# A change to a kernel

A Trainium2 kernel in Tile. Each change is traced through the code before it is run; then its result is given, and at the end why.

## The inputs

From the reference program:

~~~python
D_MODEL = 1024
BATCH = 1
SEQ = 512
DEPTH = 2
CHUNK = 64
N_META = 16
N_A_LAYERS = DEPTH // 2
N_B_LAYERS = DEPTH - N_A_LAYERS
D_RNN = 3 * D_MODEL // 2
N_LRU_BLOCKS = 16
LRU_BLOCK = D_RNN // N_LRU_BLOCKS
LRU_C = 8.0
CONV_A_WIDTH = 4
N_FOX_HEADS = 16
FOX_HEAD_DIM = D_MODEL // N_FOX_HEADS
Q_BLOCK = 128
D_FF = ((8 * D_MODEL // 3 + 255) // 256) * 256
CONV_F_WIDTH = 3
DN_ALPHA = (2 * DEPTH) ** 0.25
DN_BETA = (8 * DEPTH) ** -0.25
LN_EPS = 1e-5
SSD_D_INNER = D_MODEL
SSD_HEADDIM = 64
SSD_HEADS = SSD_D_INNER // SSD_HEADDIM
SSD_GROUPS = 2
SSD_STATE = 128
SSD_CONV = 5
SSD_CHUNK = 128
MLSTM_D = D_MODEL
MLSTM_HEADS = 8
MLSTM_HEADDIM = MLSTM_D // MLSTM_HEADS
MLSTM_CHUNK = 128
GLA_HEADS = 4
GLA_DK = D_MODEL // 2
GLA_DV = D_MODEL
GLA_HEAD_DK = GLA_DK // GLA_HEADS
GLA_HEAD_DV = GLA_DV // GLA_HEADS
GLA_RANK = 16
GLA_TAU = 16.0
GLA_CHUNK = 64
FFN_DIM = 11 * D_MODEL // 4
FFN_CONV = 3
NORM_EPS = 1e-6
SSD_XBC = SSD_D_INNER + 2 * SSD_GROUPS * SSD_STATE
def setup_inputs(seed=0):
    out = dict(first_inputs(seed))
    for name, value in second_inputs(seed + 1).items():
        if name != "x":
            out[name + "_2"] = value
    return out
def setup_inputs(seed=0):
    import zlib
    import numpy as np
    out = dict(_drawn_inputs(seed))
    spreads = {}
    factors = {'a_b_r': 25.186, 'a_b_i': 8.0, 'ab_ig_bias_2': 8.0}
    for name, (base, spread) in spreads.items():
        noise = np.random.default_rng([zlib.crc32(name.encode()), seed]).standard_normal(out[name].shape)
        drawn = base * np.exp(spread * noise) if base else spread * noise
        out[name] = jnp.asarray(drawn.astype(out[name].dtype))
    for name, factor in factors.items():
        out[name] = (out[name] * factor).astype(out[name].dtype)
    return out
~~~

## The kernel

This version passes the check below. Parts that the changes do not touch are left out, as marked.

~~~python
from contextlib import ExitStack, nullcontext
import numpy as np
import concourse.bass as bass
import concourse.tile as tile
from concourse import mybir
F32 = mybir.dt.float32
F32R = mybir.dt.float32r
I32 = mybir.dt.int32
AF = mybir.ActivationFunctionType
ALU = mybir.AluOpType
PSUM = bass.MemoryType.PSUM
T1 = 528
T2 = 512
SPL = 272
OFF = 512 - SPL
# ... lines 16 to 30 left out
ROW = {}
_o = 0
for _n, _c in (("fb", 16), ("dtb", 32), ("alog", 32), ("dsk", 16), ("igb", 16), ("fgb", 16)):
    ROW[_n] = _o
    _o += _c
NROW = _o
CST = {}
_o = 0
for _n, _c in (("ident", 128), ("up", 128), ("lo", 128), ("one", 128), ("mf", 128), ("mb", 128),
               ("last", 128), ("first", 128), ("oh_s", 32), ("oh_m", 16), ("oh_q", 2), ("oh_c", 16), ("bd", 256)):
    CST[_n] = _o
    _o += _c
NCST = _o
def const_array():
    c = np.zeros((128, NCST), np.float32)
    p = np.arange(128)[:, None]
    f = np.arange(128)[None, :]
    def put(n, a):
        c[:, CST[n]:CST[n] + a.shape[1]] = a
    put("ident", (p == f) * 1.0)
    put("up", (p <= f) * 1.0)
    put("lo", (p >= f) * 1.0)
    put("one", np.ones((128, 128)))
    put("mf", np.where(f >= p, 0.0, NEG))
    put("mb", np.where(f <= p, 0.0, NEG))
    put("last", (p == 127) * np.ones((1, 128)))
    put("first", (p == 0) * np.ones((1, 128)))
    put("oh_s", ((p < 64) & (p % 32 == np.arange(32)[None, :])) * 1.0)
    j = np.arange(16)[None, :]
    put("oh_m", (p % 64 == (j // 8) * 32 + j % 8) * 1.0)
    put("oh_q", ((p < 64) & (p % 32 == np.arange(2)[None, :])) * 1.0)
    put("oh_c", ((p < 64) & (p % 32 == j)) * 1.0)
    return c
def slabs_of(kt):
    out, k = [], 0
    while k < kt:
        n = min(4, kt - k)
        out.append((k, k + n))
        k += n
    return out
class Stream:
# ... lines 72 to 76 left out
    def add(self, key, ap):
        self.items.append((key, ap))
    def pump(self):
        nc = self.B.nc
        lim = min(len(self.items), self.pos + self.ahead, self.live + self.nhl)
        while True:
            while self.dma_n < min(len(self.items), self.prep_n + self.nraw):
                ap = self.items[self.dma_n][1]
                t = self.raw.tile([128, 512], F32, tag="wr", name="wr", bufs=self.nraw)
                n = ap.shape[1]
                nc.sync.dma_start(out=t[:ap.shape[0], :n], in_=ap)
                self.raws[self.dma_n] = (t, n, ap.shape[0])
# ... lines 89 to 92 left out
            h = self.hl.tile([128, 512], F32R, tag="wh", name="wh", bufs=self.nhl)
            l = self.hl.tile([128, 512], F32R, tag="wl", name="wl", bufs=self.nhl)
# ... lines 95 to 98 left out
    def get(self, key):
        i = self.pos
        assert self.items[i][0] == key, (self.items[i][0], key)
        self.pos += 1
        self.pump()
        while self.prep_n <= i:
            raise RuntimeError("slab not there: %r" % (key,))
        h, l = self.done.pop(i)
        return i, h, l
    def release(self, i):
        self.gone.add(i)
        while self.live in self.gone:
            self.gone.remove(self.live)
            self.live += 1
        self.pump()
class Build:
# ... lines 115 to 121 left out
    def row(self, name, n):
        return self.ROWS[:, ROW[name]:ROW[name] + n]
# ... lines 124 to 127 left out
    def bank(self, b, n=512):
        return self.ps[:, b * 512:b * 512 + n]
# ... lines 130 to 132 left out
        mm = self.nc.tensor.matmul
        mm(out, wh, xl, start=start, stop=False)
        mm(out, wh, xh, start=False, stop=False)
        mm(out, wl, xh, start=False, stop=stop)
    def add_fm(self, name, mts, kt, head=0):
        ap = self.a[name]
        mts = list(mts)
        for si, (k0, k1) in enumerate(slabs_of(kt)):
            for m in mts[:head]:
                self.ws.add((name, m, si), ap[m, :, k0 * 128:k1 * 128])
        for m in mts[head:]:
            for si, (k0, k1) in enumerate(slabs_of(kt)):
                self.ws.add((name, m, si), ap[m, :, k0 * 128:k1 * 128])
    def tile_fm(self, base, slabs, kt, x, ranges, hook=None, free=False):
        mm = self.nc.tensor.matmul
        for si, (k0, k1) in enumerate(slabs_of(kt)):
            _, wh, wl = slabs[si]
            for k in range(k0, k1):
# ... lines 151 to 153 left out
                xh, xl = x(k)
# ... lines 155 to 160 left out
    def proj(self, name, mts, kt, x, R, evac, bases, one=None, head=0, tail=0, tail_evac=None,
             hooks=None, pre=()):
        hooks = hooks or {}
        nm = len(mts)
        nb = len(bases)
# ... lines 166 to 173 left out
        def mm1(base, sl, k, xh, xl, r, last):
            mm = self.nc.tensor.matmul
            _, wh, wl = sl[k // 4]
# ... lines 177 to 183 left out
        if head:
# ... lines 185 to 190 left out
            for k in range(kt):
                if ("h", k) in hooks:
                    hooks["h", k]()
                xh, xl = x(k)
# ... lines 195 to 198 left out
            for k in range(kt):
                xh, xl = x(k)
# ... lines 201 to 241 left out
    def proj_gen(self, name, m, kt, x, R, base, evac):
        mm = self.nc.tensor.matmul
        sl = [self.ws.get((name, m, si)) for si in range(len(slabs_of(kt)))]
        for half, (t0, t1) in enumerate(R):
            o = self.ps[:, base + t0:base + t1]
            for k in range(kt):
                _, wh, wl = sl[k // 4]
                c = slice(k % 4 * 128, k % 4 * 128 + 128)
                xh, xl = x(k)
# ... lines 251 to 260 left out
    def tile_gen(self, name, m, kt, x, R, base, evac):
        sl = {}
        for k in range(kt):
            if k % 4 == 0:
                sl = self.ws.get((name, m, k // 4))
            i, wh, wl = sl
            c = slice(k % 4 * 128, k % 4 * 128 + 128)
            xh, xl = x(k)
# ... lines 269 to 278 left out
    def setup(self, ctx):
        tc, nc = self.tc, self.nc
        base = ctx.enter_context(tc.tile_pool(name="base", bufs=1))
# ... lines 282 to 285 left out
        self.ps = psp.tile([128, 4096], F32, name="ps")
        self.P = base.tile([128, NPAR], F32, name="par")
        self.ROWS = base.tile([128, NROW], F32, name="rows")
        self.IDENT = base.tile([128, 128], F32, name="IDENT")
# ... lines 290 to 297 left out
        self.RC = base.tile([128, 4], F32, name="RC")
        self.RH = base.tile([128, 4], F32, name="RH")
        self.ws = Stream(self, wraw, whl, 3, 8)
# ... lines 301 to 309 left out
    def x(self, k):
        return self.xH[:, k], self.xL[:, k]
# ... lines 312 to 319 left out
    def dump_x(self, dst, T):
        nc = self.nc
        with self.tc.tile_pool(name="dmx", bufs=1) as p:
# ... lines 323 to 339 left out
        t0, t1 = L.R[0][0], L.R[1][1]
# ... lines 341 to 355 left out
        t0, t1 = r
# ... lines 357 to 373 left out
        base = banks
        for (t0, t1) in L.R:
            nc.tensor.matmul(self.ps[:, base + t0:base + t1], L.MC, L.S1[:, t0:t1], start=True, stop=True)
        t0, t1 = L.R[0][0], L.R[1][1]
# ... lines 378 to 386 left out
        t0, t1 = L.R[half]
# ... lines 388 to 393 left out
        ve = self.nc.vector
# ... lines 395 to 411 left out
    def ln_stat(self, L, half, b0=6, b1=7):
        nc = self.nc
        t0, t1 = L.R[half]
        n = t1 - t0
        bl = self.tok_blocks(t0, t1)
        nb = len(bl)
        cb = b0 * 512
        s1 = L.S1d if L.nce < 6 else L.y[:, 6]
        mm = nc.tensor.matmul
        one = self.MEAN[:, 0:1]
# ... lines 422 to 440 left out
        rp, mp = self.ps[:, b1 * 512:b1 * 512 + n], self.ps[:, cb + 32:cb + 32 + n]
# ... lines 442 to 449 left out
        t0, t1 = L.R[half]
# ... lines 451 to 453 left out
        nc.scalar.activation(y, y, AF.Identity, bias=self.par(L.b[0], L.b[1] + k), scale=self.par(L.g[0], L.g[1] + k))
        nc.scalar.activation(self.xH[:, k, t0:t1], y, AF.Copy)
        self.sub(self.xL[:, k, t0:t1], y, self.xH[:, k, t0:t1])
    def softplus(self, pool, x, n, name, out=None, neg=False):
        nc = self.nc
        z = pool.tile([128, n], F32, name=name + "z")
        s = pool.tile([128, n], F32, name=name + "s")
        q = pool.tile([128, n], F32, name=name + "q")
        o = out if out is not None else pool.tile([128, n], F32, name=name + "o")
        nc.scalar.activation(z, x, AF.Abs)
        nc.scalar.activation(z, z, AF.Exp, scale=-1.0)
        nc.vector.tensor_scalar(s, z, 2.0, 1.0, ALU.add, ALU.mult)
        nc.vector.reciprocal(out=s, in_=s)
        nc.vector.tensor_tensor(s, s, z, ALU.mult)
        nc.vector.tensor_tensor(z, s, s, ALU.mult)
        nc.vector.tensor_scalar(q, z, 1.0 / 17, 1.0 / 15, ALU.mult, ALU.add)
        for c in (13, 11, 9, 7, 5, 3):
            nc.vector.tensor_tensor(q, q, z, ALU.mult)
            nc.vector.tensor_scalar(q, q, 1.0, 1.0 / c, ALU.mult, ALU.add)
        nc.vector.tensor_tensor(q, q, z, ALU.mult)
        nc.vector.tensor_scalar(q, q, 2.0, 2.0, ALU.mult, ALU.add)
        nc.vector.tensor_tensor(q, q, s, ALU.mult)
        nc.scalar.activation(z, x, AF.Relu, scale=-1.0 if neg else 1.0)
        nc.vector.tensor_tensor(o, q, z, ALU.add)
        return o
# ... lines 479 to 487 left out
    def rec(self):
        nc, tc = self.nc, self.tc
        T = T1
        R = [(0, SPL), (SPL, T1)]
# ... lines 492 to 500 left out
        sp = self.softplus(pool, self.par("lam", 0, 12), 12, "sp", neg=True)
# ... lines 502 to 504 left out
        def tl(name, bufs, dt=F32):
            return pool.tile([128, T], dt, tag=name, name=name, bufs=bufs)
# ... lines 507 to 509 left out
        for g in range(4):
            rr, rH, rL = {}, {}, {}
            def evac_rec(m, base):
                i = m - 12 - 3 * g
                ti = m - 12
                acc = rr[i] = tl("rr", 3)
# ... lines 516 to 523 left out
            for o in range(3):
                ti = 3 * g + o
                for w in ("awr", "awi"):
# ... lines 527 to 529 left out
                    for q, (n, i) in enumerate(ps):
                        _, wh, wl = sl[w][n // 4]
# ... lines 532 to 569 left out
    def load_cst(self, pool, names, rnames):
        nc = self.nc
        self.cs, self.csr = {}, {}
        w = {n: (NCST if i + 1 == len(CST) else list(CST.values())[i + 1]) - CST[n] for i, n in enumerate(CST)}
        for n in dict.fromkeys(list(names) + list(rnames)):
            t = pool.tile([128, w[n]], F32, name="c_" + n)
            nc.sync.dma_start(out=t, in_=self.a["cst"][:, CST[n]:CST[n] + w[n]])
            self.cs[n] = t
        for n in rnames:
            t = pool.tile([128, w[n]], F32R, name="r_" + n)
            nc.scalar.activation(t, self.cs[n], AF.Copy)
            self.csr[n] = t
    def add_tm(self, name, n, kt):
        for h in (range(n) if isinstance(n, int) else n):
            for k in range(kt):
                self.ws.add((name, h, k), self.a[name][h, :, k * 512:(k + 1) * 512])
    def proj_tm(self, name, h, kt, x, blocks, banks, evac, ncol=512, kmap=None):
        nc = self.nc
        mm = nc.tensor.matmul
        for k in range(kt):
            i, wh, wl = self.ws.get((name, h, k))
            xh, xl = x(k)
            for j, (t0, t1) in enumerate(blocks):
                o = self.ps[:t1 - t0, banks[j] * 512:banks[j] * 512 + ncol]
                mm(o, xl[:, t0:t1], wh[:, :ncol], start=(k == 0), stop=False)
                mm(o, xh[:, t0:t1], wh[:, :ncol], start=False, stop=False)
                mm(o, xh[:, t0:t1], wl[:, :ncol], start=False, stop=(k == kt - 1))
# ... lines 597 to 602 stand in the diff
        self.add_fm("wk", range(3), 8, self.head)
        self.ws.add(("wf", 0, 0), self.a["wf"])
        self.add_fm("wk", range(3, 8), 8)
        self.add_tm("wv", [0], 8)
        self.add_fm("bin", [0], 8)
        self.add_tm("wv", [1], 8)
        for m in range(8):
            self.add_fm("bin", [m + 1, m + 8] if m < 7 else [15], 8)
        self.add_fm("bout", range(8), 8)
    def fox(self, L_in):
        nc, tc = self.nc, self.tc
        T = T1
        R = [(0, SPL), (SPL, T1)]
        R2 = [(14, SPL), (SPL, T1)]
        BL = [(128 * j, min(T, 128 * j + 128)) for j in range(5)]
        mm = nc.tensor.matmul
        es = ExitStack()
        pool = es.enter_context(tc.tile_pool(name="fox", bufs=1))
        self.load_cst(pool, ["up", "one"], ["ident", "mf", "mb", "oh_q", "oh_c"])
        kst = [pool.tile([128, T], F32R, name="kst%d" % h) for h in range(16)]
# ... lines 623 to 625 left out
        hooks = self.ln_hooks(L_in) if L_in else {}
# ... lines 627 to 637 left out
        def gates():
            i, wh, wl = self.ws.get(("wf", 0, 0))
            for j, (t0, t1) in enumerate(BL):
                o = self.ps[:t1 - t0, zb + 16 * j:zb + 16 * j + 16]
                for k in range(8):
                    xh, xl = self.x(k)
                    c = slice(16 * k, 16 * k + 16)
                    mm(o, xl[:, t0:t1], wh[:, c], start=(k == 0), stop=False)
                    mm(o, xh[:, t0:t1], wh[:, c], start=False, stop=False)
                    mm(o, xh[:, t0:t1], wl[:, c], start=False, stop=(k == 7))
            self.ws.release(i)
            nc.gpsimd.memset(zz, 0.0)
            nc.gpsimd.memset(ncT, 0.0)
            nc.gpsimd.memset(ncR.bitcast(F32), 0.0)
            fb = self.row("fb", 16)
            nc.vector.tensor_tensor(zz[:, :64].rearrange("p (j h) -> p j h", j=4),
                                    self.ps[:, zb:zb + 64].rearrange("p (j h) -> p j h", j=4),
                                    fb.unsqueeze(1).to_broadcast([128, 4, 16]), ALU.add)
            nc.vector.tensor_tensor(zz[:16, 64:80], self.ps[:16, zb + 64:zb + 80], fb[:16], ALU.add)
            nlf = self.softplus(pool, zz, 80, "lf", neg=True)
            for j, (t0, t1) in enumerate(BL):
                n = t1 - t0
                o = self.ps[:n, zb + 16 * j:zb + 16 * j + 16]
                for i in range(j):
                    mm(o, self.cs["one"][:, :n], nlf[:, 16 * i:16 * i + 16], start=(i == 0), stop=False)
                mm(o, self.cs["up"][:n, :n], nlf[:n, 16 * j:16 * j + 16], start=(j == 0), stop=True)
            nc.vector.tensor_copy(ncT[:, :64], self.ps[:, zb:zb + 64])
            nc.vector.tensor_copy(ncT[:16, 64:80], self.ps[:16, zb + 64:zb + 80])
            tb = 3 * 1024 + 256
            for j, (t0, t1) in enumerate(BL):
                n = t1 - t0
                self.transpose(self.ps[:16, tb + t0:tb + t1], ncT[:n, 16 * j:16 * j + 16], n)
            pv = self.ps[:16, tb:tb + T]
            nc.scalar.activation(ncR[0:16], pv, AF.Copy)
            nc.vector.tensor_tensor(ncR[32:48], pv, ncR[0:16].bitcast(F32), ALU.subtract)
        hooks["m", 3] = gates
        self.proj("wk", list(range(8)), 8, self.x, R, evac_k, [OFF, 1024 + OFF, 2048 + OFF],
                  head=3 if L_in else 0, hooks=hooks)
# ... lines 676 to 691 left out
        ident, mf, mb = self.csr["ident"], self.csr["mf"], self.csr["mb"]
        q0, q1 = 14, T
        def tl(name, bufs, n=T, dt=F32):
            return pool.tile([128, n], dt, tag=name, name=name, bufs=bufs)
        nst = [0]
        pb = 0
# ... lines 698 to 718 left out
        def max_part(m):
# ... lines 720 to 722 left out
            for j, (a, b) in enumerate(QT):
                for e in range(2):
                    h = 2 * m + e
                    oh = self.csr["oh_c"][:, h:h + 1]
# ... lines 727 to 733 left out
                    for (c0, c1) in parts:
                        o = self.ps[:, base + c0:base + c1]
                        mm(o, qHH[e][hr[e], a:b], kst[h][hr[e], c0:c1], start=True, stop=False)
                        last = c1 == b
# ... lines 738 to 762 left out
        def attn(m):
# ... lines 764 to 768 left out
            def pv_part(e, half, j, nk, c0, n, pt):
# ... lines 770 to 772 left out
                last = j == 1 + 3 * half
# ... lines 774 to 850 left out
        at, gg = attn(7), g_part(7)
# ... lines 852 to 893 left out
        S = self.S2[:, t0:t1]
# ... lines 895 to 898 left out
    def pre_r(self, t0, t1):
        nc = self.nc
        n = t1 - t0
        nb = n // 128
# ... lines 903 to 918 left out
        t0, t1 = r
# ... lines 920 to 931 left out
    def rn_stat(self, N, half):
        t0, t1 = N.R[half]
        n = t1 - t0
        nb = len(self.tok_blocks(0, n))
# ... lines 936 to 941 left out
        t0, t1 = N.R[half]
# ... lines 943 to 957 left out
    def dense_rn(self, name, kt, x, N, bases, one):
# ... lines 959 to 963 left out
        self.proj(name, list(range(8)), kt, x, N.R, evac, bases, one=one, tail=N.tail, tail_evac=tail_evac,
                  hooks={"tA": lambda: self.rn_stat(N, 0), "tE": lambda: self.rn_apply(N, 0)})
    def ln_x2(self, L, half, gi):
        t0, t1 = L.R[half]
        nc = self.nc
        for k in range(8):
            y = L.y[:, k, t0:t1]
            nc.vector.tensor_tensor(y, y, L.r[half], ALU.mult)
            (nc.vector if k in self.XV else nc.gpsimd).tensor_tensor(y, y, L.mr[half], ALU.subtract)
            b, g = self.par(L.b[0], L.b[1] + k), self.par(L.g[0], L.g[1] + k)
            if k % 2:
                nc.vector.tensor_scalar(y, y, g, b, ALU.mult, ALU.add)
            else:
# ... lines 977 to 984 stand in the diff
            self.add_fm("wk2", [h], 8)
            if h % 2:
                self.ws_tm("wz", h // 2)
        self.add_tm("wo", 2, 8)
        self.add_fm("abo", range(8), 16)
    def ws_tm(self, name, q):
        for k in range(8):
            if k % 2 == 0:
                self.ws.add((name, q, k // 2), self.a[name][q, :, k * 256:(k + 2) * 256])
    def split_rows(self, dst, src, p, q):
        nc = self.nc
        nc.scalar.activation(dst[0:p], src, AF.Copy)
        nc.vector.tensor_tensor(dst[q:q + p], src, dst[0:p].bitcast(F32), ALU.subtract)
    def mix(self, hooks, R, gnext):
        nc, tc = self.nc, self.tc
        mm = nc.tensor.matmul
        ve, po, ac = nc.vector, nc.gpsimd, nc.scalar
        es = ExitStack()
# ... lines 1003 to 1010 stand in the diff
        yT = pool.tile([128, 4, 1024], F32, name="yT")
        sm = es.enter_context(tc.tile_pool(name="mixs", bufs=1))
        ev1 = ExitStack()
        v1 = ev1.enter_context(tc.tile_pool(name="mixv", bufs=1)).tile([128, 4, 8, 129], F32, name="v1")
        po.memset(v1[:, :, :, 128:129], 1.0)
        def s32(name, n=128):
            return sm.tile([128, n], F32, name=name)
        def v3(t, h=None):
            return t.rearrange("p (c h) -> p c h", c=4)
        e1 = ExitStack()
        sp = e1.enter_context(tc.tile_pool(name="ssd", bufs=1, side="right"))
        xsT = sp.tile([128, 4, 1024], F32, name="xsT")
        bF = [sp.tile([128, T2], F32, name="bF%d" % g) for g in range(2)]
        cF = [sp.tile([128, T2], F32, name="cF%d" % g) for g in range(2)]
        bT = sp.tile([128, 4, 256], F32, name="bT")
        def tl(name):
            if name == "H":
                return sp.tile([128, T2], F32, tag="H", name="H", bufs=2)
            return sp.tile([128, T2], F32, tag="w", name=name, bufs=6)
        ntr = [0]
        def trans4(src, dst, scale):
            b = 6 + ntr[0] % 2
            ntr[0] += 1
            for c, (a, e) in enumerate(CH):
                self.transpose(bank(b)[:, a:e], src[:, a:e])
            ac.activation(dst, bank(b).rearrange("p (c f) -> p c f", c=4), AF.Copy, scale=scale)
        def evac_x(m, base):
            u, acc, th = tl("u"), tl("acc"), tl("th")
            ve.tensor_tensor(u, self.ps[:, base:base + T2], self.RR[:, :T2], ALU.mult)
            self.conv_psum(acc, base, [(self.par("xcw", 12 * j + m), j - 2) for j in (2, 0, 1, 3, 4)],
                           self.par("xcb", m), 0, T2, 0, T2, u)
# ... lines 1042 to 1112 stand in the diff
            for a, e in CH:
                mm(bank(b)[:, a:e], bF[g][:, a:e], cF[g][:, a:e], start=True, stop=True)
            t = sp.tile([128, T2], F32, name="cb%d" % g)
            ac.activation(t, bank(b), AF.Copy)
            cb.append(t)
        def states():
            for g in range(2):
                for d in range(2):
                    H = tl("H")
                    order = [0, 1, 2, 3] if d == 0 else [3, 2, 1, 0]
                    for n, c in enumerate(order):
                        gs = slice(512 * g, 512 * g + 512)
                        if n:
                            b = 7
                            mm(bank(b), cF[g][:, CH[c][0]:CH[c][1]], H, start=True, stop=True)
                            t = tl("it")
                            ve.tensor_tensor(t.rearrange("p (h e) -> p h e", h=8),
                                             bank(b).rearrange("p (h e) -> p h e", h=8), hb(ecs, c, d, g), ALU.mult)
                            po.tensor_tensor(yT[:, c, gs], yT[:, c, gs], t, ALU.add)
                        if n < 3:
                            x_e = tl("xe")
                            po.tensor_tensor(x_e.rearrange("p (h e) -> p h e", h=8),
                                             xsT[:, c, gs].rearrange("p (h e) -> p h e", h=8), hb(xe, c, d, g), ALU.mult)
                            b = 7
                            mm(bank(b), bT[:, c, 128 * g:128 * g + 128], x_e, start=True, stop=True)
                            if n == 0:
                                ac.activation(H, bank(b), AF.Copy)
                            else:
                                H3 = H.rearrange("p (h e) -> p h e", h=8)
                                po.tensor_tensor(H3, H3, hb(dec, c, d, g), ALU.mult)
                                ve.tensor_tensor(H, H, bank(b), ALU.add)
# ... lines 1144 to 1171 stand in the diff
            ve.tensor_tensor(yv, yv, o.rearrange("p (c e) -> p c e", c=4), ALU.add)
            next(st, None)
        for _ in st:
            pass
        def evac_v(n):
            def f(j, b):
                ac.activation(v1[:, j, 4 * n:4 * n + 4, 0:128], bank(b).rearrange("p (h e) -> p h e", h=4), AF.Copy,
                              scale=self.RC[:, j:j + 1])
            return f
        for n in range(2):
            self.proj_tm("wv2", n, 8, self.x, CH, [0, 1, 2, 3], evac_v(n))
        e1.close()
# ... lines 1184 to 1190 stand in the diff
        for d in range(2):
            mm(pb[:, 32 * d:32 * d + 32], tri[d], v3(lf)[:, :, 8 * d:8 * d + 8], start=True, stop=True)
        mm(pb[:, 64:128], self.cs["one"], lf, start=True, stop=True)
        for d in range(2):
            ve.tensor_copy(v3(fc)[:, :, 8 * d:8 * d + 8], pb[:, 32 * d:32 * d + 32].rearrange("p (c h) -> p c h", c=4))
        ve.tensor_copy(ft, pb[:, 64:128])
        pk = [tp.tile([128, 160], F32, name="pk%d" % i) for i in range(3)]
        hmt = [tp.tile([40, T2], F32, name="hmt%d" % i) for i in range(3)]
        for i, src in enumerate((lf, ig, fc)):
            ve.memset(pk[i], 0.0)
            for d in range(2):
                ve.tensor_copy(v3(pk[i])[:, :, 32 * d:32 * d + 8], v3(src)[:, :, 8 * d:8 * d + 8])
            b = 6 + i % 2
            for c, (a, e) in enumerate(CH):
                self.transpose(bank(b)[:40, a:e], pk[i][:, 40 * c:40 * c + 40])
            ve.tensor_copy(hmt[i], bank(b)[:40])
        lfR, igR, fcR = hmt
        Mh = tp.tile([40, T2], F32, name="Mh")
# ... lines 1209 to 1221 stand in the diff
            a, e = CH[c]
            ve.tensor_tensor(fcR[0:8, a:e], fcR[0:8, a:e], Mh[0:8, a - 1:a].to_broadcast([8, 128]), ALU.add)
            a, e = CH[3 - c]
            ve.tensor_tensor(fcR[32:40, a:e], fcR[32:40, a:e], Mh[32:40, e:e + 1].to_broadcast([8, 128]), ALU.add)
        put(Sr, fcR)
        MT, ME, fl, co, so_ = s32("MT", 64), s32("ME", 64), s32("fl", 64), s32("co", 64), s32("so_", 64)
        for c, (a, e) in enumerate(CH):
            self.transpose(bank(6)[:, 40 * c:40 * c + 40], Mh[:, a:e], 40)
        for d in range(2):
            ve.tensor_copy(v3(MT)[:, :, 8 * d:8 * d + 8],
                           bank(6)[:, :160].rearrange("p (c h) -> p c h", c=4)[:, :, 32 * d:32 * d + 8])
        for d, n in enumerate(("last", "first")):
            mm(bank(7)[:, 32 * d:32 * d + 32], self.cs[n], v3(MT)[:, :, 8 * d:8 * d + 8], start=True, stop=True)
        for d in range(2):
            ve.tensor_copy(v3(ME)[:, :, 8 * d:8 * d + 8], bank(7)[:, 32 * d:32 * d + 32].rearrange("p (c h) -> p c h", c=4))
        ac.activation(fl, MT, AF.Exp, scale=-1.0)
        ve.tensor_tensor(co, ft, fc, ALU.subtract)
        ve.tensor_tensor(co, co, ig, ALU.add)
        ve.tensor_tensor(co, co, ME, ALU.subtract)
        ac.activation(co, co, AF.Exp)
        ve.tensor_tensor(so_, ft, ME, ALU.subtract)
        for c in range(1, 4):
            for d, cc, cp in ((0, c, c - 1), (1, 3 - c, 4 - c)):
                o = slice(16 * cc + 8 * d, 16 * cc + 8 * d + 8)
                ve.tensor_tensor(so_[:, o], so_[:, o], ME[:, 16 * cp + 8 * d:16 * cp + 8 * d + 8], ALU.add)
        ac.activation(so_, so_, AF.Exp)
        e3.close()
        e4 = ExitStack()
        wp = e4.enter_context(tc.tile_pool(name="mlw", bufs=1, side="right"))
        def mt(name, bufs=None, n=T2):
            if bufs is None:
                return wp.tile([128, n], F32, tag="w", name=name, bufs=7)
            return wp.tile([128, n], F32, tag=name, name=name, bufs=bufs)
# ... lines 1255 to 1262 stand in the diff
                for kk in range(2):
                    k = 2 * k2 + kk
                    xh, xl = self.x(k)
                    w = slice(256 * kk, 256 * kk + 256)
                    for c, (a, e) in enumerate(CH):
                        o = bank(c, 256)
                        mm(o, xl[:, a:e], wh[:, w], start=(k == 0), stop=False)
                        mm(o, xh[:, a:e], wh[:, w], start=False, stop=False)
                        mm(o, xh[:, a:e], wl[:, w], start=False, stop=(k == 7))
                self.ws.release(i)
            for c in range(4):
                th = mt("zt", 2, 256)
                zc = mt("zc", 2, 256)
                ac.activation(th, bank(c, 256), AF.Tanh, scale=self.RH[:, c:c + 1])
                ac.activation(zc, bank(c, 256), AF.Copy, scale=self.RC[:, c:c + 1])
                ve.scalar_tensor_tensor(th, th, 1.0, zc, ALU.add, ALU.mult)
                yv = yT[:, c, 256 * q:256 * q + 256]
                po.tensor_tensor(yv, yv, th, ALU.mult)
        for h in range(8):
            qF[h], kF[h] = mt("qF", 2), mt("kF", 2)
            def ev(dst, scale):
                def f(m, base):
                    ve.scalar_tensor_tensor(dst, self.ps[:, base:base + T2], scale, self.RR[:, :T2], ALU.mult, ALU.mult)
                return f
            self.proj("wq", [h], 8, self.x, [(0, 256), (256, T2)], ev(qF[h], 1.0), [0], one=[0])
            self.proj("wk2", [h], 8, self.x, [(0, 256), (256, T2)], ev(kF[h], 128.0 ** -0.5), [0], one=[512])
            kt = mt("kt")
            for a, e in CH:
                self.transpose(bank(6)[:, a:e], kF[h][:, a:e])
            ac.activation(kt, bank(6), AF.Copy)
            qk = mt("qk")
            for a, e in CH:
                mm(bank(7)[:, a:e], kF[h][:, a:e], qF[h][:, a:e], start=True, stop=True)
            ac.activation(qk, bank(7), AF.Copy)
# ... lines 1297 to 1304 stand in the diff
                mm(bank(b), oh[:, col:col + 1].to_broadcast([128, 128]), Sr, start=True, stop=True)
                qs = mt("qs")
                ac.activation(qs, bank(b), AF.Exp)
                po.tensor_tensor(qs, qs, qF[h], ALU.mult)
                kw = mt("kw")
                cv = v3(co)[:, :, col:col + 1].to_broadcast([128, 4, 128])
                po.tensor_tensor(kw.rearrange("p (c e) -> p c e", c=4), kt.rearrange("p (c e) -> p c e", c=4), cv,
# ... lines 1312 to 1315 left out
                for n, c in enumerate(order[:3]):
                    o = bank(4 + nseg[0] % 2, 129)
                    nseg[0] += 1
                    mm(o, kw[:, CH[c][0]:CH[c][1]], v1[:, c, h], start=True, stop=True)
# ... lines 1320 to 1322 left out
                    else:
                        ve.scalar_tensor_tensor(t, prev, so_[:, 16 * c + col:16 * c + col + 1], o, ALU.mult, ALU.add)
# ... lines 1325 to 1327 left out
                for c, (a, e) in enumerate(CH):
# ... lines 1329 to 1417 left out
    def ffn2(self, l, em_in, hooks, gi, gnext):
        es = ExitStack()
        R = [(0, 256), (256, T2)]
        bases = [256, 1024 + 256, 2048 + 256]
        one = [b * 512 for b in range(6)]
        up = [b * 512 for b in (6, 0, 1, 2, 3, 4, 5, 7)]
# ... lines 1424 to 1442 left out
    def gla(self, em_in, hooks, gnext):
        nc, tc = self.nc, self.tc
        mm = nc.tensor.matmul
        ve, po, ac = nc.vector, nc.gpsimd, nc.scalar
        bank = self.bank
        CH = [(128 * c, 128 * c + 128) for c in range(4)]
        R = [(0, 256), (256, T2)]
# ... lines 1450 to 1460 left out
        hooks = dict(hooks)
# ... lines 1462 to 1470 left out
        self.proj("ggk", list(range(4)), 8, self.x, R, sc(kF, 1.0), bases, one=[6 * 512],
                  head=3 if hooks else 0, hooks=hooks)
# ... lines 1473 to 1479 left out
        ve.tensor_copy(mk[0], self.cs["up"])
        ve.tensor_copy(mk[1], self.cs["lo"])
# ... lines 1482 to 1490 left out
        i, wh, wl = self.ws.get(("glr", 0, 0))
        for k in range(8):
            xh, xl = self.x(k)
# ... lines 1494 to 1521 left out
        for h in range(4):
            qp, Sp = {}, {}
            for d in range(2):
# ... lines 1525 to 1552 left out
                lo, hi = (0, 384) if d == 0 else (128, 512)
# ... lines 1554 to 1560 left out
                    Sn = wp.tile([128, 256], F32, tag="S", name="S", bufs=3)
# ... lines 1562 to 1620 left out
    def conv_psum(self, acc, base, taps, bias, lo, hi, o0, o1, src=None):
# ... lines 1622 to 1634 left out
        self.add_fm(nm[0], [x for m in range(22) for x in (m, m + 22)], 8, self.head)
        self.add_fm(nm[1], range(8), 22)
    def ffn_up(self, l, wname, cw, cb, es, R, lo, o0, causal, head, hooks, bases, one=None, em_in=None):
        nc = self.nc
        T = R[1][1]
# ... lines 1640 to 1643 left out
        def evac(m, base):
            ap = accs[0]
            gate = m < 22
            acc = ap.tile([128, T1], F32, tag="accg" if gate else "accv", name="acc", bufs=2)
# ... lines 1648 to 1664 left out
        ea = ExitStack()
        hooks = dict(hooks)
# ... lines 1667 to 1674 left out
            accs[0] = ea.enter_context(self.tc.tile_pool(name="acc", bufs=1, side="right"))
# ... lines 1676 to 1679 left out
        self.proj(wname, mts, 8, self.x, R, evac, bases, one=one, head=head, hooks=hooks)
        ea.close()
        return hs
    def ffn1(self, l, L_in, R, lo, o0, gnext=None):
# ... lines 1684 to 1686 left out
        hooks = self.ln_hooks(L_in) if L_in else {}
# ... lines 1688 to 1711 left out
        self.proj(name, list(range(8)), kt, x, R, evac, bases, tail=tail, tail_evac=tail_evac, pre=pre,
                  hooks={("mk", L.nce): mk, "tA": lambda: self.ln_stat(L, 0), "tE": lambda: self.ln_apply(L, 0)})
# ... lines 1714 to 1720 left out
    def run(self):
        tc, nc = self.tc, self.nc
        with ExitStack() as ctx:
# ... lines 1724 to 1729 left out
            R = [(0, SPL), (SPL, T1)]
            RB = [(0, 256), (256, T2)]
            first = self.phases[0]
# ... lines 1733 to 1791 left out
def pack(i):
    d = {}
    f = {}
    xm = np.concatenate([i["meta"], i["x"][0]], 0)
# ... lines 1796 to 1812 left out
    rows = np.concatenate([i["kv_f_b"], i["ab_dt_bias_2"].reshape(-1), i["ab_a_log_2"].reshape(-1),
# ... lines 1814 to 1870 left out
~~~

## The check

Each version is built for the chip and then run in the instruction-level simulator with its race detector on. The run must end, and the outputs must be finite and agree with the reference within bounds. A version can fail by a data race, a semaphore race, a deadlock, NaN or inf, wrong values, a read of memory that it has not written, or a refusal by the build. The simulator fills memory that was never written with NaN and refuses most reads of bytes that still belong to an earlier tile. Tile gives a tile its slot at its first write; tiles of one tag take their slots in the order in which the code first writes them, while other ready work may be reordered; a deadlock over slots is found when the kernel is built.

## Change 1, to the kernel above

~~~diff
--- before.py
+++ after.py
@@ -597,6 +597,33 @@
             self.ws.release(i)
         for j in range(len(blocks)):
             evac(j, banks[j])
+    def narrow(self, key, n, pk, gf, base, T, outs):
+        nc = self.nc
+        mm = nc.tensor.matmul
+        i, wh, wl = self.ws.get(key)
+        for q in range(2):
+            c = slice(4 * n * q, 4 * n * q + 4 * n)
+            p3 = pk[q].bitcast(F32R).rearrange("p (k w) -> p k w", k=4)
+            if n < 64:
+                nc.vector.memset(pk[q], 0.0)
+            nc.scalar.activation(p3[:, :, 0:n], wh[:, c].rearrange("p (k w) -> p k w", k=4).bitcast(F32), AF.Copy)
+            nc.vector.tensor_copy(p3[:, :, 64:64 + n], wl[:, c].rearrange("p (k w) -> p k w", k=4).bitcast(F32))
+        self.ws.release(i)
+        rg = [(0, T)] if T <= 512 else [(0, SPL), (SPL, T)]
+        for k in range(8):
+            w = pk[k // 4].bitcast(F32R)[:, 128 * (k % 4):128 * (k % 4) + 64 + n]
+            xh, xl = self.x(k)
+            for j in ((1, 0) if k else (0, 1)):
+                for t0, t1 in rg:
+                    o = self.ps[:64 + n, base + t0:base + t1]
+                    if j == 0:
+                        mm(o, w, xh[:, t0:t1], start=(k == 0), stop=(k == 7))
+                    else:
+                        mm(o[:n], w[:, :n], xl[:, t0:t1], start=False, stop=False)
+        nc.scalar.activation(gf[:64 + n, :T], self.ps[:64 + n, base:base + T], AF.Copy)
+        for o, t0, t1 in outs:
+            mm(o, gf[:n, t0:t1], self.IDENT[:n, :n], start=True, stop=False)
+            mm(o, gf[64:64 + n, t0:t1], self.IDENT[64:64 + n, 64:64 + n], start=False, stop=True)
     def transpose(self, out, x, p=128):
         self.nc.tensor.transpose(out, x, self.IDENT[:p, :p])
     def plan_fox(self):
@@ -977,8 +1004,9 @@
                 nc.scalar.activation(y, y, AF.Identity, bias=b, scale=g)
             self.pre_x(k, t0 - 16, t1 - 16, gi)
     def plan_mix(self):
-        self.add_fm("wxbc", [8, 9, 10, 11] + list(range(8)), 8, self.head)
+        self.add_fm("wxbc", [8, 9, 10], 8, self.head)
         self.ws.add(("wdg", 0, 0), self.a["wdg"])
+        self.add_fm("wxbc", [11] + list(range(8)), 8)
         self.add_tm("wv2", 2, 8)
         for h in range(8):
             self.add_fm("wq", [h], 8)
@@ -1003,8 +1031,6 @@
         pool = es.enter_context(tc.tile_pool(name="mix", bufs=1))
         bank = self.bank
         self.load_cst(pool, ["up", "lo", "one", "last", "first"], ["ident", "mf", "mb", "oh_s", "oh_m"])
-        noh_s = pool.tile([128, 32], F32R, name="noh_s")
-        ac.activation(noh_s, self.cs["oh_s"], AF.Copy, scale=-1.0)
         ident, masks = self.csr["ident"], (self.csr["mf"], self.csr["mb"])
         tri = (self.cs["up"], self.cs["lo"])
         CH = [(128 * c, 128 * c + 128) for c in range(4)]
@@ -1042,71 +1068,71 @@
             ac.activation(th, acc, AF.Tanh, scale=0.5)
             ve.scalar_tensor_tensor(acc, th, 1.0, acc, ALU.add, ALU.mult)
             if m < 8:
-                trans4(acc, xsT[:, :, 128 * m:128 * m + 128], 0.5)
+                xm = xsT[:, :, 128 * m:128 * m + 128]
+                trans4(acc, xm, 0.5)
+                po.tensor_tensor(yT[:, :, 128 * m:128 * m + 128].rearrange("p c (h e) -> p c h e", h=2),
+                                 xm.rearrange("p c (h e) -> p c h e", h=2),
+                                 self.row("dsk", 16)[:, 2 * m:2 * m + 2].unsqueeze(1).unsqueeze(3).to_broadcast(
+                                     [128, 4, 2, 64]), ALU.mult)
             elif m < 10:
                 ac.activation(bF[m - 8], acc, AF.Copy, scale=0.5)
                 trans4(acc, bT[:, :, 128 * (m - 8):128 * (m - 7)], 0.5)
             else:
                 ac.activation(cF[m - 10], acc, AF.Copy, scale=0.5)
+        dt, dta, ld, cs, tot = s32("dt"), s32("dta"), s32("ld"), s32("cs"), s32("tot")
+        ecs, xe, dec = s32("ecs"), s32("xe"), s32("dec")
+        lf, ig = s32("lf", 64), s32("ig", 64)
+        csR = sp.tile([128, T2], F32R, name="csR")
+        def rowb(n, h):
+            return self.row(n, h).unsqueeze(1).to_broadcast([128, 4, h])
+        def gates():
+            gp = bank(5, 256)
+            self.narrow(("wdg", 0, 0), 64, [tl("pk"), tl("pk")], tl("gf"), 4 * 512, T2,
+                        [(gp[:, 64 * c:64 * c + 64], a, e) for c, (a, e) in enumerate(CH)])
+            gs_ = s32("gs_", 256)
+            gv = gs_.rearrange("p (c h) -> p c h", c=4)
+            ve.tensor_tensor(gv, gp.rearrange("p (c h) -> p c h", c=4), self.RC.unsqueeze(2).to_broadcast([128, 4, 64]),
+                             ALU.mult)
+            spx = s32("spx", 192)
+            sv = spx.rearrange("p (c h) -> p c h", c=4)
+            ve.tensor_tensor(sv[:, :, 0:32], gv[:, :, 0:32], rowb("dtb", 32), ALU.add)
+            ve.tensor_tensor(v3(ig), gv[:, :, 32:48], rowb("igb", 16), ALU.add)
+            ve.tensor_tensor(sv[:, :, 32:48], gv[:, :, 48:64], rowb("fgb", 16), ALU.add)
+            ve.tensor_scalar(sv[:, :, 32:48], sv[:, :, 32:48], -1.0, 0.0, ALU.mult, ALU.add)
+            so = self.softplus(sm, spx, 192, "sx").rearrange("p (c h) -> p c h", c=4)
+            ve.tensor_copy(v3(dt), so[:, :, 0:32])
+            ve.tensor_scalar(v3(lf), so[:, :, 32:48], -1.0, 0.0, ALU.mult, ALU.add)
+            ea = s32("ea", 32)
+            ve.tensor_copy(ea, so[:, 0, 0:32])
+            ac.activation(ea, self.row("alog", 32), AF.Exp)
+            ve.scalar_tensor_tensor(v3(dta), v3(dt), -1.0, ea.unsqueeze(1).to_broadcast([128, 4, 32]), ALU.mult, ALU.mult)
+            pb = bank(4)
+            for d in range(2):
+                mm(pb[:, 64 * d:64 * d + 64], tri[d], v3(dta)[:, :, 16 * d:16 * d + 16], start=True, stop=True)
+            mm(pb[:, 128:256], self.cs["one"], dta, start=True, stop=True)
+            for d in range(2):
+                ve.tensor_copy(v3(cs)[:, :, 16 * d:16 * d + 16], pb[:, 64 * d:64 * d + 64].rearrange("p (c h) -> p c h", c=4))
+            ve.tensor_copy(tot, pb[:, 128:256])
+            ac.activation(ecs, cs, AF.Exp)
+            ac.activation(dec, tot, AF.Exp)
+            ve.tensor_tensor(xe, tot, cs, ALU.subtract)
+            ac.activation(xe, xe, AF.Exp)
+            ve.tensor_tensor(xe, xe, dt, ALU.mult)
+            for c, (a, e) in enumerate(CH):
+                self.transpose(bank(5)[:32, a:e], cs[:, 32 * c:32 * c + 32])
+            self.split_rows(csR, bank(5)[:32], 32, 32)
+            ve.tensor_scalar(ld, dt, 1e-37, 1.0, ALU.max, ALU.mult)
+            ac.activation(ld, ld, AF.Ln)
+            ve.tensor_tensor(ld, ld, cs, ALU.subtract)
+        hooks = dict(hooks)
+        nh = 3 if hooks else 0
+        hooks["m", 3] = gates
         bases = [b * 512 + 512 - R[0][1] for b in (0, 2, 4)]
         self.proj("wxbc", [8, 9, 10, 11] + list(range(8)), 8, self.x, R, evac_x, bases, one=[0, 512, 1024, 1536],
-                  head=3 if hooks else 0, hooks=hooks)
-        i, wh, wl = self.ws.get(("wdg", 0, 0))
-        gp = bank(4, 256)
-        for c, (a, e) in enumerate(CH):
-            o = gp[:, 64 * c:64 * c + 64]
-            for k in range(8):
-                xh, xl = self.x(k)
-                w = slice(64 * k, 64 * k + 64)
-                mm(o, xl[:, a:e], wh[:, w], start=(k == 0), stop=False)
-                mm(o, xh[:, a:e], wh[:, w], start=False, stop=False)
-                mm(o, xh[:, a:e], wl[:, w], start=False, stop=(k == 7))
-        self.ws.release(i)
-        gs_ = s32("gs_", 256)
-        gv = gs_.rearrange("p (c h) -> p c h", c=4)
-        ve.tensor_tensor(gv, gp.rearrange("p (c h) -> p c h", c=4), self.RC.unsqueeze(2).to_broadcast([128, 4, 64]),
-                         ALU.mult)
-        def rowb(n, h):
-            return self.row(n, h).unsqueeze(1).to_broadcast([128, 4, h])
-        spx = s32("spx", 192)
-        ig = s32("ig", 64)
-        sv = spx.rearrange("p (c h) -> p c h", c=4)
-        ve.tensor_tensor(sv[:, :, 0:32], gv[:, :, 0:32], rowb("dtb", 32), ALU.add)
-        ve.tensor_tensor(v3(ig), gv[:, :, 32:48], rowb("igb", 16), ALU.add)
-        ve.tensor_tensor(sv[:, :, 32:48], gv[:, :, 48:64], rowb("fgb", 16), ALU.add)
-        ve.tensor_scalar(sv[:, :, 32:48], sv[:, :, 32:48], -1.0, 0.0, ALU.mult, ALU.add)
-        so = self.softplus(sm, spx, 192, "sx").rearrange("p (c h) -> p c h", c=4)
-        dt, dta, lf, cs, tot = s32("dt"), s32("dta"), s32("lf", 64), s32("cs"), s32("tot")
-        ve.tensor_copy(v3(dt), so[:, :, 0:32])
-        ve.tensor_scalar(v3(lf), so[:, :, 32:48], -1.0, 0.0, ALU.mult, ALU.add)
-        ea = s32("ea", 32)
-        ve.tensor_copy(ea, so[:, 0, 0:32])
-        ac.activation(ea, self.row("alog", 32), AF.Exp)
-        ve.scalar_tensor_tensor(v3(dta), v3(dt), -1.0, ea.unsqueeze(1).to_broadcast([128, 4, 32]), ALU.mult, ALU.mult)
-        pb = bank(5)
-        for d in range(2):
-            mm(pb[:, 64 * d:64 * d + 64], tri[d], v3(dta)[:, :, 16 * d:16 * d + 16], start=True, stop=True)
-        mm(pb[:, 128:256], self.cs["one"], dta, start=True, stop=True)
-        for d in range(2):
-            ve.tensor_copy(v3(cs)[:, :, 16 * d:16 * d + 16], pb[:, 64 * d:64 * d + 64].rearrange("p (c h) -> p c h", c=4))
-        ve.tensor_copy(tot, pb[:, 128:256])
-        ecs, xe, dec = s32("ecs"), s32("xe"), s32("dec")
-        ac.activation(ecs, cs, AF.Exp)
-        ac.activation(dec, tot, AF.Exp)
-        ve.tensor_tensor(xe, tot, cs, ALU.subtract)
-        ac.activation(xe, xe, AF.Exp)
-        ve.tensor_tensor(xe, xe, dt, ALU.mult)
-        csR = sp.tile([128, T2], F32R, name="csR")
-        ve.memset(csR.bitcast(F32), 0.0)
-        for c, (a, e) in enumerate(CH):
-            self.transpose(bank(6)[:32, a:e], cs[:, 32 * c:32 * c + 32])
-        self.split_rows(csR, bank(6)[:32], 32, 32)
+                  head=nh, hooks=hooks)
         def hb(t, c, d, g):
             o = 32 * c + 16 * d + 8 * g
             return t[:, o:o + 8].unsqueeze(2).to_broadcast([128, 8, 64])
-        for c in range(4):
-            po.tensor_tensor(yT[:, c].rearrange("p (h e) -> p h e", h=16), xsT[:, c].rearrange("p (h e) -> p h e", h=16),
-                             self.row("dsk", 16).unsqueeze(2).to_broadcast([128, 16, 64]), ALU.mult)
         cb = []
         for g in range(2):
             b = 6 + g
@@ -1144,28 +1170,24 @@
                         yield
         st = states()
         nseg = [0]
-        def seg(oh, noh, rows, rows2, col, mask, extra=None):
+        def seg(t, oh, rows, col, mask, bias, nb):
             b = 4 + nseg[0] % 2
             nseg[0] += 1
             o = bank(b)
-            mm(o, oh[:, col:col + 1].to_broadcast([128, 128]), rows, start=True, stop=False)
-            for a, e in CH:
-                mm(o[:, a:e], rows2[:, a:e], noh[:, col:col + 1].to_broadcast([128, 128]), start=False, stop=False)
+            mm(o, oh[:, col:col + 1].to_broadcast([oh.shape[0], 128]), rows, start=True, stop=False)
             mm(o.rearrange("p (c l) -> p c l", c=4), ident, mask.unsqueeze(1).to_broadcast([128, 4, 128]),
                start=False, stop=True)
-            return o
+            for c, (a, e) in enumerate(CH):
+                ac.activation(t[:, a:e], o[:, a:e], AF.Exp, bias=bias[:, nb * c + col:nb * c + col + 1])
         for h in range(16):
             E = []
             for d in range(2):
-                o = seg(self.csr["oh_s"], noh_s, csR, csR, 16 * d + h, masks[d])
                 t = tl("E")
-                ac.activation(t, o, AF.Exp)
-                t3 = t.rearrange("p (c l) -> p c l", c=4)
-                po.tensor_tensor(t3, t3, v3(dt)[:, :, 16 * d + h:16 * d + h + 1].to_broadcast([128, 4, 128]), ALU.mult)
+                seg(t, self.csr["oh_s"][:64], csR[:64], 16 * d + h, masks[d], ld, 32)
                 E.append(t)
             ve.tensor_tensor(E[0], E[0], E[1], ALU.add)
             ve.tensor_tensor(E[0], E[0], cb[h // 8], ALU.mult)
-            o = bank(6, 256)
+            o = bank(6)[:, 256 * (h % 2):256 * (h % 2) + 256]
             for c, (a, e) in enumerate(CH):
                 mm(o[:, 64 * c:64 * c + 64], E[0][:, a:e], xsT[:, c, 64 * h:64 * h + 64], start=True, stop=True)
             yv = yT[:, :, 64 * h:64 * h + 64]
@@ -1184,7 +1206,8 @@
         eh, e2, e3 = ExitStack(), ExitStack(), ExitStack()
         hm = eh.enter_context(tc.tile_pool(name="mlh", bufs=1, side="right")).tile([128, 4, 1024], F32, name="hm")
         mp = e2.enter_context(tc.tile_pool(name="mls", bufs=1, side="right"))
-        Ar, Br, Sr = (mp.tile([128, T2], F32R, name=n) for n in ("Ar", "Br", "Sr"))
+        Ar, Sr = (mp.tile([128, T2], F32R, name=n) for n in ("Ar", "Sr"))
+        Bt = s32("Bt", 64)
         tp = e3.enter_context(tc.tile_pool(name="mlt", bufs=1, side="right"))
         fc, ft = s32("fc", 64), s32("ft", 64)
         pb = bank(5)
@@ -1209,13 +1232,12 @@
         ve.memset(Mh, 0.0)
         ve.tensor_tensor_scan(Mh[0:8], lfR[0:8], igR[0:8], 0.0, ALU.add, ALU.max)
         ve.tensor_tensor_scan(Mh[32:40, ::-1], lfR[32:40, ::-1], igR[32:40, ::-1], 0.0, ALU.add, ALU.max)
-        for t in (Ar, Br, Sr):
+        for t in (Ar, Sr):
             ve.memset(t.bitcast(F32), 0.0)
         def put(dst, src):
             ac.activation(dst[0:40], src, AF.Copy)
             ve.tensor_tensor(dst[64:104], src, dst[0:40].bitcast(F32), ALU.subtract)
-        ve.tensor_tensor(igR, igR, fcR, ALU.subtract)
-        put(Br, igR)
+        ve.tensor_tensor(Bt, ig, fc, ALU.subtract)
         ve.tensor_tensor(fcR, fcR, Mh, ALU.subtract)
         put(Ar, fcR)
         for c in range(1, 4):
@@ -1255,8 +1277,6 @@
         oh = self.csr["oh_m"]
         qF, kF = {}, {}
         def z_part(q):
-            for j2 in range(2):
-                pass
             sl = []
             for k2 in range(4):
                 i, wh, wl = self.ws.get(("wz", q, k2))
@@ -1297,8 +1317,7 @@
             for d in range(2):
                 col = 8 * d + h
                 W = mt("W")
-                o = seg(oh, oh, Ar, Br, col, masks[d])
-                ac.activation(W, o, AF.Exp)
+                seg(W, oh, Ar, col, masks[d], Bt, 16)
                 ve.tensor_tensor(W, W, qk, ALU.mult)
                 b = 4 + nseg[0] % 2
                 nseg[0] += 1
~~~

### Trace

1. Hunks in order.
- Adds `narrow`: repacks the `wdg` slab into `pk[0..1]` (hi at columns 0:n, lo at 64:64+n of each 128), accumulates into `ps[:64+n, base:base+T]`, copies to `gf`, then two identity matmuls per output.
- `plan_mix`: the `wdg` slab moves to after `wxbc` tiles 8, 9, 10.
- `noh_s` removed.
- `evac_x` now writes `yT` per m on GpSimd; the gate block becomes the hook `gates` at `("m", 3)`, in banks 4 and 5, with three new tag-"w" tiles; new `ld`; the `csR` memset is removed.
- `seg` loses the second matmul set and gains four Exp with a `bias` pointer; the output in bank 6 alternates halves.
- `Br` replaced by `Bt`; an empty loop removed; the mLSTM call to `seg` is adapted.

2. Stream order. The plan is head tiles 8, 9, 10, then `wdg`, then 11, 0..7. With `mts = [8, 9, 10, 11, 0, ...]`, index 3 is tile 11, so a hook fired before it asks for `("wdg", 0, 0)` at the right position. The point where `proj` fires `("m", 3)` is left out; `plan_fox` has the same shape with `wf` after three tiles and `hooks["m", 3] = gates`. `nh` is computed before `gates` is added, so it keeps the old value.

3. Packing, n = 64. The slab is 512 wide, k-major, 64 per k. For q = 0, `c` = 0:256, and for q = 1, 256:512. `p3[:, :, 0:64]` and `p3[:, :, 64:128]` cover all 512 columns, so skipping the memset leaves no gap. `w` for k = 0 is `pk[0][:, 0:128]`, for k = 5 `pk[1][:, 128:256]`, for k = 7 `pk[1][:, 384:512]`. All of it is written beforehand.

4. Accumulation in bank 4. T = 512 gives `rg = [(0, 512)]`, one full bank. k = 0: j = 0 with `start=True` on 128 partitions, then j = 1 adds `wh·xl` on partitions 0:64. k = 4: j = 1, then j = 0. k = 7: j = 1, then j = 0 with `stop=True`. Rows 0:64 hold `wh·xh + wh·xl`, rows 64:128 hold `wl·xh`. One start, and it covers all four quadrants, so the group is sound. Bank 4 overlaps `bases[2]` only for the head tiles, and the dependence runs through the tile `ps`.

5. The final loop. `gp = bank(5, 256)`, and `o = gp[:, 64c:64c+64]` spans partitions 0:128. For c = 0:
`mm(o, gf[:n, t0:t1], self.IDENT[:n, :n], start=True, stop=False)` has its operands at partitions 0:64, K = 64;
`mm(o, gf[64:64 + n, t0:t1], self.IDENT[64:64 + n, 64:64 + n], start=False, stop=True)` has them at partitions 64:128, K = 64.
The Trainium skill, "TensorE: Matmul & The Clock Gate", says the row of the tile position comes from the start partition of `lhsT` and `rhs`, and that matmuls on distinct row groups run concurrently. So the first is row tile 0 and the second row tile 64.

6. Do the two write the same bank and quadrant at once? Both name the same `o`: bank 5, columns 0:64, all four quadrants. The Trainium skill, "PSUM — Partial Sum Buffer", says different row tiles cannot access one bank at the same time, that software must synchronise them, and that the measured result is error 1004 at four or more fp32 columns; here there are 64. The second matmul also has to add onto what the first is still writing.

7. Is there anything between them? They are adjacent on TensorE with no instruction of another engine in between. Tile gives two TensorE instructions queue order only, which does not suffice across these two row tiles, and both write the one tile `self.ps`. No manual dependence or wait is printed. The pattern repeats for c = 1, 2, 3 (columns 64:128, 128:192, 192:256), and the row-0 matmul of c+1 follows the row-64 matmul of c in the same bank: seven unordered neighbouring pairs. This is a PSUM bank conflict, present on every schedule.

8. Can the build refuse earlier? The operands of each matmul start at the same partition, 0 or 64, both F32, and the output starts at partition 0. `pk` is an F32 tile written and read through `bitcast(F32R)`, by ScalarE and VectorE, so its producers write F32R; the Trainium skill does not say more on a VectorE F32R output, and the printed `ve.tensor_tensor(dst[64:104], ...)` writes F32R too. Space grows by `ld` (512 B) and `Bt` (256 B), and shrinks by `Br` (2048 B) and `noh_s` (128 B).

9. Tag "w" has 6 slots. `gates` takes `pk`, `pk`, `gf`; the `pk` tiles free after the k loop and `gf` after the identity matmuls. Each `evac_x` takes three and releases them without needing anything from `gates`. Whether an evacuation is deferred past the hook is left out; in either order no release depends on a later first write.

10. `csR` without its memset. `split_rows(csR, ..., 32, 32)` writes rows 0:32 and 32:64 over all 512 columns; the only read after it is now `csR[:64]` with `oh_s[:64]`. Written rows match read rows.

11. SSD arithmetic. Old: `exp(cs[l] - cs[s] + mask) * dt[s]`. New: the bias is `ld = ln(max(dt, 1e-37)) - cs`, per partition s, at column `32c + 16d + h`, which is the layout of `v3(cs)`. First call column 0, last 96 + 31 = 127, inside 128. The bias is applied before the exponential, so the exponent is unchanged and the floor keeps Ln finite.

12. mLSTM. `Bt = ig - fc` token-major, column `16c + 8d + h`, at most 63 of 64; `ig` is written in `gates` and `fc` above. It equals the old `igR - fcR`, taken before `fcR` was altered. `Ar` keeps its memset for the full 128-row read.

13. `yT`. Each m in 0..7 writes columns 128m:128m+128 with heads 2m, 2m+1, covering 1024 columns before `states`. GpSimd reads only SBUF there. Bank 6 halves: each matmul is a start-and-stop group, and Tile serialises same-bank pairs of two engines.

14. Weighing. Arithmetic, coverage and stream order close. The one fault found is the pair of accumulating matmuls from row tiles 0 and 64 into bank 5 with queue order alone, met in `narrow` before any later value matters. The forecast is a data race on that PSUM bank; a refusal of the same pair at build time is the lesser possibility.

Verdict before the run: it fails with a data race (chance of passing: 20 in 100).

### Result

The version failed with a data race.

~~~text
PsumBankConflict: PSUM bank conflict (core 0): PE WRITE(ps_70) and the earlier PE WRITE(ps_70) both use PSUM bank 5, partitions 0-31, and nothing orders them: the earlier instruction is PE instruction #11526 and engine PE is only synchronized with PE instructions through #11521. PSUM collision: two Tensor Engine matmuls from different row tiles (stationary operands at SBUF partitions 0 and 64, tiling mode 64x128) write the same PSUM bank quadrant (partitions 0-127 and 0-127) without ordering. The PE array runs different row tiles of one tiling mode concurrently; on trn2 this is NRT error 1004 (PSUM_COLLISION) at 4 or more fp32 columns per matmul and silently wrong sums at 1-2 columns.
Prior Instruction I-16933 :  PE Matmult wait:S[Activation_49]>=1227 out=[dt.float32@ps_70_set+2560:[[4096, 128], [1, 64]]] in=[dt.float32@IDENT_73_set:[[128, 64], [1, 64]], dt.float32@gf_16905_set:[[512, 64], [1, 128]]] start_tensor_calc=True stop_tensor_calc=False tile_size=(64, 128) tile_position=(0, 0) 
Current Instruction I-16934 :  PE Matmult out=[dt.float32@ps_70_set+2560:[[4096, 128], [1, 64]]] in=[dt.float32@IDENT_73_set+8256:[[128, 64], [1, 64]], dt.float32@gf_16905_set+32768:[[512, 64], [1, 128]]] start_tensor_calc=False stop_tensor_calc=True tile_size=(64, 128) tile_position=(64, 0) 
~~~

## Trying a fix

Steps 5 to 7 found it: I-16933 at tile_position (0, 0) and I-16934 at (64, 0) are the two `IDENT` matmuls of `narrow` into bank 5. The repair needs one row tile for both; 128-row operands with column slices of `IDENT` supply it without a new tile.

~~~diff
--- before.py
+++ after.py
@@ -623,6 +623,6 @@
         nc.scalar.activation(gf[:64 + n, :T], self.ps[:64 + n, base:base + T], AF.Copy)
         for o, t0, t1 in outs:
-            mm(o, gf[:n, t0:t1], self.IDENT[:n, :n], start=True, stop=False)
-            mm(o, gf[64:64 + n, t0:t1], self.IDENT[64:64 + n, 64:64 + n], start=False, stop=True)
+            mm(o, gf[:64 + n, t0:t1], self.IDENT[:64 + n, :n], start=True, stop=False)
+            mm(o, gf[:64 + n, t0:t1], self.IDENT[:64 + n, 64:64 + n], start=False, stop=True)
     def transpose(self, out, x, p=128):
         self.nc.tensor.transpose(out, x, self.IDENT[:p, :p])
~~~

With n = 64 both matmuls contract 128 rows from partition 0, so queue order suffices. `IDENT[:, :64]` selects `gf` rows 0:64 and `IDENT[:, 64:128]` rows 64:128; the other rows add zero, since all 128 are written and finite. No space is added. What could still show is a fault later in the run: the head tile's evacuation near banks 4 and 5, likely before the hook, or the new `seg` bias. Passing is likely. Chance of passing: 85 in 100.

The patched version passed the check.

The pass confirms that both matmuls may stay once the operands of both span the same 128 rows from partition 0: the patch cures the fault with the bytes of `gf` unchanged and keeps the rest of the change. One row tile for both is not the only repair, as the try has it: the rule asks for synchronisation, so a wait on the first matmul's completion before the second would also order a pair, and each of the seven pairs would need one. The patched version was not run on a chip. No printed call has n below 64, so that branch is untested. That the head evacuation comes before the hook was a guess at left-out lines of `proj`.

## Why change 1 failed

The deciding rule is from the Trainium skill, "PSUM — Partial Sum Buffer": different row tiles may not access one bank at once, and software must synchronise them. That page gives error 1004 from four fp32 columns up, so a chip would be harmed too. Before the change, the `wdg` matmuls contracted all 128 partitions from partition 0 and wrote `gp` directly, so queue order was enough.

The trace in hindsight. Steps 5 to 7 decided it, and they hold. One clause of step 11 is false: the exponent is not unchanged, since it gains ln(dt) in place of the old product by dt; the value is the same above the floor, up to rounding, and the fault does not depend on it. Step 4 names bank 4 alone, but with `R` equal to the printed `RB` (the call of `mix` is left out) `bases[2]` is 2304, so a head tile there spans banks 4 and 5, and `gp` lies in bank 5. The doubt about a refusal at build time is settled: the kernel built and ran to this pair. Steps 2 and 9 rested on left-out lines of `proj`; the patched version leaves the stream order, the hook, both banks and tag "w" unchanged and passed. It also keeps the lines of steps 10 to 13. The failing run stopped at the first pair, so the other six pairs of step 7 were never reported.

To carry over. When a change adds matmuls whose operands start at different partitions (0 and 64 here), check whether neighbouring ones of one tiling mode write the same PSUM bank and quadrant: queue order on TensorE does not keep different row tiles of one tiling mode apart. A sum over two row blocks can be taken with operands that span all rows from partition 0, with column slices of the identity picking the block, provided that every row is written and finite.
